# A change to a kernel

A Trainium2 kernel in Tile for eight cores. Each change is traced through the code before it is run; then its result is given, and at the end why.

## The inputs

From the reference program:

~~~python
D_MODEL = 1024
BATCH = 1
SEQ = 512
DEPTH = 2
GRID_W = 64
CTX_LEN = 256
HEAD_DIM = 64
NORM_EPS = 1e-6
ROPE_BASE = 10000.0
POOL_WIDTH = 512
POOL_GROUPS = 4
POOL_WINDOWS = (2, 4, 8, 16)
POOL_GROUP_W = POOL_WIDTH // POOL_GROUPS
NA_HEADS = 8
NA_KH = 8
NA_KW = 16
NA_QC = 16
NA_KC = 32
SWA_HEADS = 8
SWA_KV_HEADS = 2
SWA_WINDOW = 128
SWA_BLOCK = 128
PEER_HEADS = 8
PEER_NKEYS = 128
PEER_EXPERTS = PEER_NKEYS * PEER_NKEYS
PEER_DKEY = 256
PEER_TOPK = 16
PEER_CHUNK = 128
NA_WIDTH = NA_HEADS * HEAD_DIM
SWA_Q_WIDTH = SWA_HEADS * HEAD_DIM
SWA_KV_WIDTH = SWA_KV_HEADS * HEAD_DIM
OFF_KN = 0
OFF_VN = OFF_KN + NA_WIDTH
OFF_KW = OFF_VN + NA_WIDTH
OFF_VW = OFF_KW + SWA_KV_WIDTH
CTX_KV_COLS = OFF_VW + SWA_KV_WIDTH
OFF_QN = CTX_KV_COLS
OFF_QW = OFF_QN + NA_WIDTH
OFF_A = OFF_QW + SWA_Q_WIDTH
OFF_G = OFF_A + POOL_WIDTH
IN_COLS = OFF_G + 3 * D_MODEL
kernel_name = 'hybrid_pool_natten_swa_peer_dit'
_drawn_inputs = setup_float32
def setup_float32(seed: int = 0) -> dict:
    key = jax.random.key(0)
    ks = jax.random.split(key, 24)
    f32 = jnp.float32
    nrm = lambda k, shape, s: jax.random.normal(k, shape, f32) * s
    return {
        'x': nrm(ks[0], (BATCH, SEQ, D_MODEL), 1.0),
        'c': nrm(ks[1], (BATCH, D_MODEL), 1.0),
        'ctx': nrm(ks[2], (BATCH, CTX_LEN, D_MODEL), 1.0),
        'c_ctx': nrm(ks[3], (D_MODEL,), 1.0),
        'ada_w': nrm(ks[4], (DEPTH, D_MODEL, 6 * D_MODEL), D_MODEL ** -0.5),
        'ada_b': nrm(ks[5], (DEPTH, 6 * D_MODEL), 0.02),
        'norm1_g': 1.0 + nrm(ks[6], (DEPTH, D_MODEL), 0.02),
        'norm2_g': 1.0 + nrm(ks[7], (DEPTH, D_MODEL), 0.02),
        'w_in': nrm(ks[8], (DEPTH, D_MODEL, IN_COLS), D_MODEL ** -0.5),
        'pool_w': nrm(ks[9], (DEPTH, POOL_GROUPS, POOL_GROUP_W, POOL_GROUP_W), POOL_GROUP_W ** -0.5),
        'pool_scale': 1.0 + nrm(ks[10], (DEPTH, POOL_WIDTH), 0.1),
        'na_rpb': nrm(ks[11], (DEPTH, NA_HEADS, 2 * NA_KH - 1, 2 * NA_KW - 1), 0.1),
        'swa_sink': nrm(ks[12], (DEPTH, SWA_HEADS), 0.5),
        'w_branch_a': nrm(ks[13], (DEPTH, POOL_WIDTH, D_MODEL), POOL_WIDTH ** -0.5),
        'w_branch_b': nrm(ks[14], (DEPTH, NA_WIDTH, D_MODEL), NA_WIDTH ** -0.5),
        'w_branch_c': nrm(ks[15], (DEPTH, SWA_Q_WIDTH, D_MODEL), SWA_Q_WIDTH ** -0.5),
        'w_out': nrm(ks[16], (DEPTH, D_MODEL, D_MODEL), D_MODEL ** -0.5),
        'peer_wq': nrm(ks[17], (DEPTH, D_MODEL, PEER_HEADS * PEER_DKEY), D_MODEL ** -0.5),
        'peer_keys': nrm(ks[18], (DEPTH, PEER_HEADS, 2, PEER_NKEYS, PEER_DKEY // 2), (PEER_DKEY // 2) ** -0.5),
        'peer_u': nrm(ks[19], (DEPTH, PEER_EXPERTS, D_MODEL), D_MODEL ** -0.5),
        'peer_v': nrm(ks[20], (DEPTH, PEER_EXPERTS, D_MODEL), 0.5),
        'final_g': 1.0 + nrm(ks[21], (D_MODEL,), 0.02),
    }
def setup_float32(seed=0):
    import zlib
    import numpy as np
    out = dict(_drawn_inputs(seed))
    spreads = {}
    factors = {'swa_sink': 8.0, 'final_g': 7.55, 'na_rpb': 2.688}
    for name, (base, spread) in spreads.items():
        noise = np.random.default_rng([zlib.crc32(name.encode()), seed]).standard_normal(out[name].shape)
        drawn = base * np.exp(spread * noise) if base else spread * noise
        out[name] = __import__('jax').numpy.asarray(drawn.astype(out[name].dtype))
    for name, factor in factors.items():
        out[name] = (out[name] * factor).astype(out[name].dtype)
    return out
def setup_inputs():
    return {k: jnp.asarray(v).astype(jnp.bfloat16) for k, v in setup_float32(0).items()}
~~~

## The kernel

This version passes the check below. Parts that the changes do not touch are left out, as marked.

~~~python
import ml_dtypes
import numpy as np
import concourse.bass as bass
from concourse import mybir
from concourse.kernels.custom_comms.mesh import tile_mesh_allgather_device, tile_mesh_alltoall_device
RG = [list(range(8))]
ALL = ("core_a", "core_b", "hbm")
A = mybir.AluOpType
AF = mybir.ActivationFunctionType
X = mybir.AxisListType.X
BF = mybir.dt.bfloat16
F16 = mybir.dt.float16
F32 = mybir.dt.float32
I32 = mybir.dt.int32
U16 = mybir.dt.uint16
EPS = 1e-6
NEG = -1e30
def input_shard_spec():
    return {
        "x": (None, ALL, None),
        "ctx": (None, ALL, None),
        "ada_w": (None, None, ALL),
        "ada_b": (None, ALL),
        "na_rpb": (None, ALL, None, None),
        "swa_sink": (None, ALL),
        "peer_wq": (None, None, ALL),
        "peer_keys": (None, ALL, None, None, None),
        "peer_u": (None, ALL, None),
        "peer_v": (None, ALL, None),
    }
def _consts():
    c = {}
    c["ident"] = np.eye(128, dtype=np.float16)
    c["iota"] = np.tile(np.repeat(np.arange(128, dtype=np.float16), 16)[None], (128, 1))
    c["iota16"] = np.tile(np.tile(np.arange(16, dtype=np.float16), 16)[None], (128, 1))
# ... lines 36 to 45 left out
    R = np.zeros((128, 128), np.float16)
    for m in range(64):
        if m % 32 < 16:
            R[64 + m + 16, 64 + m] = -1
        else:
            R[64 + m - 16, 64 + m] = 1
    c["rot"] = R
# ... lines 53 to 55 left out
    B = np.zeros((31, 127), np.float16)
# ... lines 57 to 61 left out
    cc = np.arange(64)[:, None]
    st = np.clip(cc - 8, 0, 48)
    k = np.arange(64)[None]
    c["cmask"] = np.tile(np.where((k >= st) & (k < st + 16), 0.0, NEG).astype(np.float32), (2, 1))
    bands = np.zeros((8, 128, 5, 144), np.float32)
    for r in range(8):
        w = (2, 4, 8, 16)[r // 2]
        for T, blks in ((512, (0, 1, 3)), (256, (0, 1))):
            for bi, b in enumerate(blks):
                slot = bi if T == 512 else 3 + bi
                for pp in range(128):
                    tp = 128 * b + pp
                    for j in range(144):
                        tt = 128 * b - 8 + j
                        if 0 <= tt < T:
                            lo, hi = min(max(tt - w // 2, 0), T), min(max(tt - w // 2 + w, 0), T)
                            v = (1.0 / (hi - lo)) if lo <= tp < hi else 0.0
                            bands[r, pp, slot, j] = v - (1.0 if tp == tt else 0.0)
    c["band"] = bands.astype(np.float16)
    return c
def kernel(tc, ins, outs):
    nc = tc.nc
    out = outs[0]
    V, S, T, G = nc.vector, nc.scalar, nc.tensor, nc.gpsimd
# ... lines 86 to 89 left out
    with es:
        const = es.enter_context(tc.sbuf_pool(name="const", bufs=1))
        wk = es.enter_context(tc.sbuf_pool(name="wk", bufs=1))
        psS = es.enter_context(tc.psum_pool(name="psS", bufs=2))
        psM = es.enter_context(tc.psum_pool(name="psM", bufs=2))
        psT = es.enter_context(tc.psum_pool(name="psT", bufs=2))
        def mmt(shape, dt=F32):
            return psM.tile(shape, dt, name="pm", tag="pm")
        def trt(shape, dt):
            return psT.tile(shape, dt, name="pt", tag="pt")
        evn = [0]
        def evac(o, i):
            evn[0] += 1
            if evn[0] % 2:
                S.copy(o, i)
            else:
                V.tensor_copy(o, i)
        def load(name, shape, dt, src, pool=const):
            t = pool.tile(shape, dt, name=name)
            nc.sync.dma_start(out=t[:], in_=src)
            return t
        SYNC = mybir.DependencyInfo(mybir.DependencyClass.Sync, mybir.DependencyReason.DATA)
        def dma(o, i, after=None):
            d = nc.sync.dma_start(out=o, in_=i)
            if after is not None:
                tc.add_manual_dep(d.ins, after.ins.name, SYNC, reason="load issued behind an exchange")
            return d
        utp = es.enter_context(tc.sbuf_pool(name="utp", bufs=1))
        rows0 = const.tile([28, 128], BF, name="rows0")
        rows1 = const.tile([48, 128], BF, name="rows1")
        dma(rows0[0:8, :], ins["c"][0].rearrange("(k p) -> k p", p=128))
        dma(rows0[8:16, :], ins["c_ctx"].rearrange("(k p) -> k p", p=128))
        dma(rows0[16:28, :], ins["ada_b"].rearrange("l (k p) -> (l k) p", p=128))
        ident = load("ident", [128, 128], F16, cn["ident"][:])
        xn = wk.tile([96, 1024], BF, name="xn")
        dma(xn[0:64, :], ins["x"][0])
        dma(xn[64:96, :], ins["ctx"][0])
        aw = utp.tile([128, 2, 8, 768], BF, name="aw", tag="vt")
        def load_aw(l, after=None):
            for hf in range(2):
                dma(aw[:, l, 4 * hf:4 * hf + 4, :],
                    ins["ada_w"][l, 512 * hf:512 * hf + 512, :].rearrange("(k p) c -> p k c", p=128), after)
        load_aw(0)
        dma(rows1[0:16, :], ins["norm1_g"].rearrange("l (k p) -> (l k) p", p=128))
# ... lines 134 to 137 left out
        def load_wz(l, which, after=None):
            if l not in wzs:
                wzs[l] = utp.tile([128, 8, 832], BF, name="wz", tag="ut")
            t = wzs[l]
            win = ins["w_in"][l]
            grp = (pid // 4) * 64
            mine = pid * 64
            segs = {"qk": ((0, 1280, 64, mine), (64, 1792, 64, mine), (128, 0, 64, mine), (192, 1024, 64, grp)),
                    "va": ((256, 512, 64, mine), (320, 1152, 64, grp), (384, 2304, 64, mine)),
                    "g0": ((448, 2816, 128, pid * 128),), "g1": ((576, 3840, 128, pid * 128),),
                    "g2": ((704, 4864, 128, pid * 128),)}[which]
            for (a, off, w, sc) in segs:
                dma(t[:, :, a:a + w], win[:, bass.ds(sc + off, w)].rearrange("(k p) c -> p k c", p=128), after)
        load_wz(0, "qk")
        rot = load("rot", [128, 128], F16, cn["rot"][:])
        rope = load("rope", [128, 4, 512], F16, cn["rope"][:])
        identb = const.tile([128, 128], BF, name="identb")
        V.tensor_copy(identb[:], ident[:])
        p = trt([128, 28], BF)
        T.transpose(p[:], rows0[:], identb[0:28, 0:28])
        cols0 = const.tile([128, 28], F32, name="cols0")
        V.tensor_copy(cols0[:], p[:])
        th = const.tile([128, 16], F32, name="th")
        S.activation(th[:], cols0[:, 0:16], AF.Tanh, scale=0.5)
        V.tensor_scalar(out=th[:], in0=th[:], scalar1=0.5, scalar2=0.5, op0=A.mult, op1=A.add)
        sil = const.tile([128, 8, 2], F16, name="sil")
# ... lines 164 to 166 left out
        def ada(l):
            pm = mmt([128, 6, 2])
            for b in range(6):
                for k in range(8):
                    T.matmul(pm[:, b, :], lhsT=aw[:, l, k, 128 * b:128 * b + 128], rhs=sil[:, k, :],
                             start=(k == 0), stop=(k == 7))
            ml = const.tile([128, 6, 2], F32, name="ml%d" % l)
            V.tensor_tensor(out=ml[:], in0=pm[:],
                            in1=cols0[:, 16 + 6 * l:22 + 6 * l].unsqueeze(2).to_broadcast([128, 6, 2]), op=A.add)
            ma = const.tile([128, 8, 12], F32, name="ma%d" % l)
            tile_mesh_allgather_device(tc, ma[:], ml[:].rearrange("p a b -> p (a b)"), "R P F -> S P R F", replica_groups=RG)
            modall[l] = ma[:].rearrange("p r (b v) -> p (r b) v", v=2)
        xT = const.tile([128, 8, 96], F32, name="xT")
        for hf in range(2):
            p = trt([128, 4, 96], BF)
            for k in range(4):
                T.transpose(p[:, k, :], xn[:, 128 * (4 * hf + k):128 * (4 * hf + k) + 128], identb[0:96, 0:96])
            V.tensor_copy(xT[:, 4 * hf:4 * hf + 4, :], p[:])
        ada(0)
        p = trt([128, 48], BF)
        T.transpose(p[:], rows1[:], identb[0:48, 0:48])
        cols1 = const.tile([128, 48], F32, name="cols1")
        V.tensor_copy(cols1[:], p[:])
        onesr = const.tile([1, 128], BF, name="onesr")
        V.memset(onesr[:], 1.0)
        mean = const.tile([128, 128], BF, name="mean")
        V.memset(mean[:], 1.0 / 1024)
        def mods(l):
            m = modall[l]
            r = {}
            for nm, s, g in (("A1", 1, cols1[:, 8 * l:8 * l + 8]), ("A2", 4, cols1[:, 16 + 8 * l:24 + 8 * l])):
                t = wk.tile([128, 8, 2], F32, name=nm, tag=nm)
# ... lines 199 to 201 left out
            t = wk.tile([128, 8, 2], F32, name="G1", tag="G1")
# ... lines 203 to 206 left out
        def rstd(n):
            sq = wk.tile([128, 8, 96], BF, name="sq", tag="sq")
            S.activation(sq[:, 0:5, 0:n], xT[:, 0:5, 0:n], AF.Square)
            V.tensor_tensor(out=sq[:, 5:8, 0:n], in0=xT[:, 5:8, 0:n], in1=xT[:, 5:8, 0:n], op=A.mult)
            pm = mmt([128, 96])
            for k in (5, 6, 7, 0, 1, 2, 3, 4):
                T.matmul(pm[:, 0:n], lhsT=mean[:], rhs=sq[:, k, 0:n], start=(k == 5), stop=(k == 4))
            v = wk.tile([128, 96], F32, name="nv", tag="nv")[:, 0:n]
            y = wk.tile([128, 96], F32, name="ny", tag="ny")[:, 0:n]
            t = wk.tile([128, 96], F32, name="nt", tag="nt")[:, 0:n]
            V.tensor_scalar(out=v, in0=pm[:, 0:n], scalar1=EPS, scalar2=None, op0=A.add)
            V.tensor_scalar(out=t.bitcast(I32), in0=v.bitcast(I32), scalar1=1, scalar2=None, op0=A.logical_shift_right)
            V.tensor_scalar(out=y.bitcast(I32), in0=t.bitcast(I32), scalar1=-1.0, scalar2=float(0x5f3759df), op0=A.mult, op1=A.add)
            for _ in range(2):
                V.tensor_tensor(out=t, in0=y, in1=y, op=A.mult)
                V.scalar_tensor_tensor(out=t, in0=t, scalar=-0.5, in1=v, op0=A.mult, op1=A.mult)
                V.scalar_tensor_tensor(out=y, in0=t, scalar=1.5, in1=y, op0=A.add, op1=A.mult)
            return y
        def norm_mod(n, Am, Bm, o):
            r = rstd(n)
            xa = wk.tile([128, 8, 96], F32, name="xa", tag="xa")
            for (k0, k1) in ((5, 8), (0, 5)):
                V.tensor_tensor(out=xa[:, k0:k1, 0:n], in0=xT[:, k0:k1, 0:n],
                                in1=r.unsqueeze(1).to_broadcast([128, k1 - k0, n]), op=A.mult)
            for k in (5, 0, 6, 1, 7, 2, 3, 4):
                for v, (a, b) in enumerate(((0, 64), (64, n))):
                    if b > a:
                        if k >= 5:
                            S.activation(o[:, k, a:b], xa[:, k, a:b], AF.Identity, scale=Am[:, k, v:v + 1], bias=Bm[:, k, v:v + 1])
                        else:
                            V.tensor_scalar(out=o[:, k, a:b], in0=xa[:, k, a:b], scalar1=Am[:, k, v:v + 1],
                                            scalar2=Bm[:, k, v:v + 1], op0=A.mult, op1=A.add)
        def add_gated(dst, src, g, t0, n, N, w):
            for v, (a, b) in enumerate(((0, 64), (64, N))):
                a, b = max(a, t0), min(b, t0 + n)
                if b > a:
                    tmp = wk.tile([128, 8, 64], F32, name="tmp", tag="tmp", bufs=2)
                    V.tensor_tensor(out=tmp[:, 0:w, 0:b - a], in0=src[:, :, a - t0:b - t0],
                                    in1=g[:, :, v:v + 1].to_broadcast([128, w, b - a]), op=A.mult)
                    V.tensor_tensor(out=dst[:, :, a:b], in0=dst[:, :, a:b], in1=tmp[:, 0:w, 0:b - a], op=A.add)
        wts = {}
        def load_side(l, what, after=None):
            d = wts.setdefault(l, {})
            if what == "br":
                for nm in ("w_branch_a", "w_branch_b", "w_branch_c"):
                    t = wk.tile([128, 4, 128], BF, name=nm, tag=nm)
                    srcw = ins[nm][l, :, bass.ds(pid * 128, 128)]
                    dma(t[:], srcw.rearrange("(g p) c -> p g c", p=128) if nm == "w_branch_a"
                        else srcw.rearrange("(n q) c -> n q c", q=4), after)
                    d[nm] = t
                t = wk.tile([128, 4, 128], BF, name="pw", tag="pw")
                dma(t[:], ins["pool_w"][l].rearrange("g c e -> c g e"), after)
                d["pw"] = t
            elif what == "rp":
                t = wk.tile([15, 31], BF, name="rp", tag="rp")
                dma(t[:], ins["na_rpb"][l, 0], after)
                d["rp"] = t
            else:
                t = wk.tile([128, 8, 256], BF, name="wq", tag="wq")
                dma(t[:], ins["peer_wq"][l].rearrange("(k p) c -> p k c", p=128), after)
                d["wq"] = t
                t = wk.tile([128, 2, 128], BF, name="kn_", tag="kn_")
# ... lines 269 to 271 left out
        for l in range(2):
            last = l == 1
            N = 64 if last else 96
            NT = 8 * N
            with tc.sbuf_pool(name="mix%d" % l, bufs=1) as mx:
                M = mods(l)
                if l == 0:
# ... lines 279 to 281 left out
                    def cload(name, shape, dt, src):
                        t = const.tile(shape, dt, name=name)
                        dma(t[:], src, first)
                        return t
# ... lines 286 to 288 left out
                    sink = const.tile([1, 2], BF, name="sink")
# ... lines 290 to 292 left out
                hT = wk.tile([128, 8, 96], F16, name="hT", tag="hT")
                norm_mod(96, M["A1"], M["B1"], hT)
                hA = wk.tile([128, 8, 8, 96], F16, name="hA", tag="hA")
                tile_mesh_allgather_device(tc, hA[:].rearrange("p r k t -> p r (k t)"), hT[:].rearrange("p k t -> p (k t)"),
                                           "R P F -> S P R F", replica_groups=RG)
                def proj_qk(w):
                    pm = mmt([128, 8, 64])
                    for k in range(8):
                        mi_ = T.matmul(pm[:], lhsT=wa[:, k, 128 * w:128 * w + 128], rhs=hA[:, :, k, 0:64], start=(k == 0), stop=(k == 7))
                        zf.append(mi_)
                    return pm
                zf = []
                def hmain(k):
                    return hA[:, :, k, 0:64]
                def hctx(k):
                    return hA[:, :, k, 64:96]
                QK = mx.tile([128, 2, 768], F16, name="QK")
                for w in range(2):
                    pm = proj_qk(w)
                    raw = mx.tile([128, 512], F16, name="raw", tag="raw", bufs=2)
# ... lines 313 to 315 left out
                    u = mx.tile([128, 512], F16, name="u", tag="u", bufs=2)
# ... lines 317 to 325 left out
                if l == 0:
                    for g in ("g0", "g1", "g2"):
                        load_wz(0, g, z0)
                    band = const.tile([128, 5, 144], F16, name="band")
# ... lines 330 to 333 left out
                def load_un(ch):
                    dma(uns[ch][:], ins["peer_u"][l, 256 * ch:256 * ch + 256, :].rearrange("(e p) d -> p e d", p=128), z0)
                def more_un():
                    ch = len(uns)
                    if ch < 8:
                        uns.append(mx.tile([128, 2, 1024], BF, name="un", tag="un", bufs=6))
                        load_un(ch)
                for _ in range(2):
                    more_un()
                vt_ = mx.tile([128, 6, 3, 64], F16, name="vt_")
                hC = mx.tile([128, 8, 768], F16, name="hC", tag="big")
# ... lines 345 to 353 left out
                gt = mx.tile([128, 3, 8, 96], F16, name="gt")
# ... lines 355 to 364 left out
                wo = mx.tile([128, 8, 1024], BF, name="wo", tag="big")
# ... lines 366 to 370 left out
                if l == 0:
                    load_side(0, "q", z0)
                    iota = const.tile([128, 128, 16], F16, name="iota")
                    dma(iota[:], cn["iota"][:].rearrange("p (j t) -> p j t", t=16), z0)
                    iota16 = const.tile([128, 16, 16], F16, name="iota16")
# ... lines 376 to 378 left out
                rpT = mx.tile([31, 15], BF, name="rpT")
                V.tensor_copy(rpT[:], p[:])
                Tt = mx.tile([128, 14, 64], BF, name="Tt")
# ... lines 382 to 394 left out
                NQ = 512 if last else 768
                obs = [mx.tile([64, 768], F16, name="ob%d" % b) for b in range(3)]
                def softmax(sp, lo, hi, P):
                    nm = mx.tile([128, 1], F32, name="nm", tag="nm", bufs=4)
                    z = mx.tile([128, 1], F32, name="z", tag="z", bufs=4)
                    V.tensor_reduce(out=nm[:], in_=sp[:, lo:hi], axis=X, op=A.max, negate=True)
                    S.activation(P[:, lo:hi], sp[:, lo:hi], AF.Exp, bias=nm[:], accum_out=z[:])
                    V.reciprocal(z[:], z[:])
                    V.tensor_scalar(out=P[:, lo:hi], in0=P[:, lo:hi], scalar1=z[:], scalar2=None, op0=A.mult)
                def attend(br, qi, keys):
                    r0 = 64 * br
                    q0 = 128 * qi
                    sp = psS.tile([128, 1024], F32, name="sp", tag="sp")
                    P = mx.tile([128, 772], F16, name="P", tag="P", bufs=2)
                    return r0, q0, sp, P
                def qk(sp, r0, q0, a, k0, n, stop):
                    T.matmul(sp[:, a:a + n], lhsT=QK[r0:r0 + 64, 0, q0:q0 + 128], rhs=QK[r0:r0 + 64, 1, k0:k0 + n],
                             start=True, stop=stop)
                def pv_(br, P, q0, blocks):
                    nb = len(blocks)
                    pt = trt([128, 6, 128], F16)
                    for i, (a, kt) in enumerate(blocks):
                        T.transpose(pt[:, i, :], P[:, a:a + 128], ident[:])
                    PT = mx.tile([128, 6, 128], F16, name="PT", tag="PT", bufs=2)
                    evac(PT[:, 0:nb, :], pt[:, 0:nb, :])
                    po = mmt([64, 128])
                    for i, (a, kt) in enumerate(blocks):
                        T.matmul(po[:], lhsT=vt_[:, kt, br, :], rhs=PT[:, i, :], start=(i == 0), stop=(i == nb - 1))
                    evac(obs[br][:, q0:q0 + 128], po[:])
                for (nb, t0, slot, q0) in ((4, 0, (0, 1, 1, 2), 0),) + (() if last else ((2, 4, (3, 4), 512),)):
                    pp = mmt([64, 512])
                    for b in range(nb):
                        o = 128 * b
# ... lines 428 to 432 left out
                        for i, (sb_, j0, j1, c0, c1) in enumerate(mm):
                            T.matmul(pp[:, c0:c1], lhsT=vt_[:, t0 + sb_, 2, :], rhs=band[:, slot[sb_], j0:j1],
                                     start=(i == 0), stop=(i == len(mm) - 1))
                    evac(obs[2][:, q0:q0 + 128 * nb], pp[:, 0:128 * nb])
                ogs = {}
                def gather_branch(br):
                    ogb = mx.tile([128, 4, 768], F16, name="og%d" % br)
                    obc = obs[br]
                    if NQ < 768:
                        G.memset(obc[:, NQ:768], 0.0)
                    tile_mesh_allgather_device(tc, ogb[:], obc[:].rearrange_multi_partition("(q p) c -> q p c", p=16),
                                               "R q p c -> S (R p) q c", replica_groups=RG)
                    ogs[br] = ogb
                gather_branch(2)
                for qi in range(4 if last else 6):
                    for br in range(2):
                        if l == 0 and qi == 1 and br == 0:
                            ada(1)
                        r0, q0, sp, P = attend(br, qi, None)
                        if qi < 4 and br == 0:
                            qk(sp, r0, q0, 0, 0, 512, False)
                            T.matmul(sp[:, 0:512], lhsT=identb[:],
                                     rhs=Tt[:, 6 - 2 * qi:14 - 2 * qi, :].rearrange("p a b -> p (a b)"), start=False, stop=True)
                            qk(sp, r0, q0, 512, 512, 256, True)
                            softmax(sp, 0, 768, P)
                            pv_(br, P, q0, [(128 * i, i) for i in range(6)])
                        elif qi < 4:
                            k0, k1 = max(0, qi - 1), min(3, qi + 1)
                            n = 128 * (k1 - k0 + 1)
                            a = 512 - n
                            m0 = 128 * (k0 - qi + 1)
                            qk(sp, r0, q0, a, 128 * k0, n, False)
                            T.matmul(sp[:, a:512], lhsT=identb[:], rhs=swm[:, m0:m0 + n], start=False, stop=True)
                            qk(sp, r0, q0, 512, 512, 256, True)
                            T.matmul(sp[:, 768:769], lhsT=onesr[:], rhs=sink[:, l:l + 1], start=True, stop=True)
                            softmax(sp, a, 769, P)
                            pv_(br, P, q0, [(a + 128 * i, k0 + i) for i in range(k1 - k0 + 1)] + [(512, 4), (640, 5)])
                        else:
                            qk(sp, r0, q0, 512, 512, 256, True)
                            hi = 768
                            if br == 1:
# ... lines 474 to 479 left out
                pwT = mx.tile([128, 4, 128], BF, name="pwT")
                p = trt([128, 4, 128], BF)
                for g in range(4):
                    T.transpose(p[:, g, :], wts[l]["pw"][:, g, :], identb[:])
                evac(pwT[:], p[:])
                sa = mx.tile([128, 4, 128], F16, name="sa")
                for g in range(4):
                    V.tensor_scalar(out=sa[:, g, :], in0=wts[l]["w_branch_a"][:, g, :], scalar1=cols1[:, 32 + 4 * l + g:33 + 4 * l + g],
                                    scalar2=None, op0=A.mult)
                cw = mx.tile([128, 4, 128], F16, name="cw")
                p = mmt([128, 4, 128])
                for g in range(4):
                    for q in range(4):
                        T.matmul(p[32 * g:32 * g + 32, q, :], lhsT=pwT[:, g, q::4], rhs=sa[:, g, :], start=True, stop=True,
                                 tile_position=(0, 32 * g))
                evac(cw[:], p[:])
                ut = utp.tile([128, 8, 16, 128], BF, name="ut", tag="ut")
                def ut_step(ch):
                    for e in range(2):
                        p = trt([128, 8, 128], BF)
                        for k in range(8):
                            T.transpose(p[:, k, :], uns[ch][:, e, 128 * k:128 * k + 128], identb[:])
                        evac(ut[:, :, 2 * ch + e, :], p[:])
                    more_un()
                for ch in range(3):
                    ut_step(ch)
                mT = mx.tile([128, 8, 96], F16, name="mT")
                for b, (wt, og_) in enumerate(((cw, ogs[2]), (wts[l]["w_branch_b"], ogs[0]), (wts[l]["w_branch_c"], ogs[1]))):
                    for (q0, nq, a, e) in ((0, 512, 0, 64),) + (() if last else ((512, 256, 64, 96),)):
                        pm = mmt([128, 512])
                        for q in range(4):
                            T.matmul(pm[:, 0:nq], lhsT=wt[:, q, :], rhs=og_[:, q, q0:q0 + nq], start=(q == 0), stop=(q == 3))
                        pmv = pm[:, 0:nq].rearrange("p (r t) -> p r t", r=8)
                        if b == 0:
                            V.scalar_tensor_tensor(out=mT[:, :, a:e], in0=gt[:, b, :, a:e], scalar=1.0, in1=pmv, op0=A.add, op1=A.mult)
                        else:
                            V.scalar_tensor_tensor(out=gt[:, b, :, a:e], in0=gt[:, b, :, a:e], scalar=1.0, in1=pmv, op0=A.add, op1=A.mult)
                            V.tensor_tensor(out=mT[:, :, a:e], in0=mT[:, :, a:e], in1=gt[:, b, :, a:e], op=A.add)
                mA = mx.tile([128, 8, 96], F16, name="mA")
                if last:
                    V.memset(mT[:, :, 64:96], 0.0)
                tile_mesh_alltoall_device(tc, mA[:], mT[:], replica_groups=RG)
                for ch in range(3, 6):
                    ut_step(ch)
                for hf in range(2):
                    pm = mmt([128, 4, 128])
                    for b in range(4):
                        for k in range(8):
                            T.matmul(pm[:, b, 0:N], lhsT=wo[:, k, 512 * hf + 128 * b:512 * hf + 128 * b + 128], rhs=mA[:, k, 0:N],
                                     start=(k == 0), stop=(k == 7))
                    add_gated(xT[:, 4 * hf:4 * hf + 4, :], pm, M["G1"][:, 4 * hf:4 * hf + 4, :], 0, N, N, 4)
                hT = wk.tile([128, 8, 96], F16, name="hT", tag="hT")
                norm_mod(N, M["A2"], M["B2"], hT)
                if last:
                    V.memset(hT[:, :, 64:96], 0.0)
                hA = wk.tile([128, 8, 8, 96], F16, name="hA", tag="hA")
                tile_mesh_allgather_device(tc, hA[:].rearrange("p r k t -> p r (k t)"), hT[:].rearrange("p k t -> p (k t)"),
                                           "R P F -> S P R F", replica_groups=RG)
                for ch in range(6, 8):
                    ut_step(ch)
            with tc.sbuf_pool(name="peer%d" % l, bufs=1) as pe:
                NCH = N // 16
                wq, kn_ = wts[l]["wq"], wts[l]["kn"]
                kT = pe.tile([128, 2, 128], BF, name="kT")
                p = trt([128, 2, 128], BF)
                for a in range(2):
                    T.transpose(p[:, a, :], kn_[:, a, :], identb[:])
                V.tensor_copy(kT[:], p[:])
                NH = 1 if last else 2
                RH = 8 // NH
                qT = pe.tile([128, 2, NCH, 8, 16], F16, name="qT")
                q0i = None
                for a in range(2):
                    for hf in range(NH):
                        pm = mmt([128, RH, N])
                        for k in range(8):
                            mi_ = T.matmul(pm[:], lhsT=wq[:, k, 128 * a:128 * a + 128], rhs=hA[:, RH * hf:RH * hf + RH, k, 0:N],
                                           start=(k == 0), stop=(k == 7))
                            q0i = q0i or mi_
                        evac(qT[:, a, :, RH * hf:RH * hf + RH, :].rearrange("p c r t -> p r c t"),
                             pm[:].rearrange("p r (c t) -> p r c t", t=16))
                vt = utp.tile([128, 16, 1024], BF, name="vt", tag="vt")
# ... lines 562 to 564 left out
                m8 = pe.tile([128, NCH, 2, 16], F32, name="m8")
                mi = pe.tile([128, NCH, 2, 16], U16, name="mi")
                mf = pe.tile([128, NCH, 2, 16], F16, name="mf")
                b8 = pe.tile([128, NCH, 16], F32, name="b8")
                ge = pe.tile([128, NCH, 16], F32, name="ge")
                bi = pe.tile([128, NCH, 16], U16, name="bi")
                bj = pe.tile([128, NCH, 2, 16], U16, name="bj")
                bf_ = pe.tile([128, NCH, 2, 16], F16, name="bf_")
                pk = pe.tile([128, NCH, 3, 16], F16, name="pk")
                zz = pe.tile([128, NCH], F32, name="zz")
                gl = pe.tile([128, 16, 8, N], F16, name="gl")
                rAs, o2s, wrs, sds = {}, {}, {}, {}
                def r1(c):
                    ps = mmt([128, 2, 128])
                    for a in range(2):
                        T.matmul(ps[:, a, :], lhsT=qT[:, a, c].rearrange("p r t -> p (r t)"), rhs=kT[:, a, :], start=True, stop=True)
                    sc = pe.tile([128, 2, 128], F32, name="sc", tag="sc", bufs=2)
                    S.copy(sc[:], ps[:])
                    s2 = pe.tile([128, 2, 128], F32, name="s2", tag="s2", bufs=1)
                    for a in range(2):
                        V.max(m8[:, c, a, 0:8], sc[:, a, :])
                        V.max_index(mi[:, c, a, 0:8], m8[:, c, a, 0:8], sc[:, a, :])
                        V.match_replace(out=s2[:, a, :], in_to_replace=m8[:, c, a, 0:8], in_values=sc[:, a, :], imm_value=-3e38)
                        V.max(m8[:, c, a, 8:16], s2[:, a, :])
                        V.max_index(mi[:, c, a, 8:16], m8[:, c, a, 8:16], s2[:, a, :])
                    cd = pe.tile([128, 16, 16], F32, name="cd", tag="cd", bufs=1)
                    V.tensor_tensor(out=cd[:], in0=m8[:, c, 0, :].unsqueeze(2).to_broadcast([128, 16, 16]),
                                    in1=m8[:, c, 1, :].unsqueeze(1).to_broadcast([128, 16, 16]), op=A.add)
                    cdf = cd[:].rearrange("p a b -> p (a b)")
                    c2 = pe.tile([128, 256], F32, name="c2", tag="c2", bufs=1)
                    V.max(b8[:, c, 0:8], cdf)
                    V.match_replace(out=c2[:], in_to_replace=b8[:, c, 0:8], in_values=cdf, imm_value=-3e38)
                    V.max(b8[:, c, 8:16], c2[:])
                    V.tensor_tensor(out=ge[:, c, :], in0=b8[:, c, :], in1=b8[:, c, 0:1].to_broadcast([128, 16]), op=A.subtract)
                    V.max_index(bi[:, c, 0:8], b8[:, c, 0:8], cdf)
                    V.max_index(bi[:, c, 8:16], b8[:, c, 8:16], c2[:])
                def r2(c):
                    S.activation(ge[:, c, :], ge[:, c, :], AF.Tanh, scale=0.5)
                    V.tensor_copy(mf[:, c], mi[:, c])
                    V.tensor_scalar(out=bj[:, c, 0, :], in0=bi[:, c, :], scalar1=4, scalar2=None, op0=A.logical_shift_right)
                    V.tensor_scalar(out=bj[:, c, 1, :], in0=bi[:, c, :], scalar1=15, scalar2=None, op0=A.bitwise_and)
                    V.tensor_copy(bf_[:, c], bj[:, c])
                    for a in range(2):
                        oh = pe.tile([128, 16, 16], F16, name="oh", tag="oh", bufs=2)
                        V.tensor_tensor(out=oh[:], in0=iota16[:], in1=bf_[:, c, a, :].unsqueeze(2).to_broadcast([128, 16, 16]), op=A.is_equal)
                        V.tensor_tensor(out=oh[:], in0=oh[:], in1=mf[:, c, a, :].unsqueeze(1).to_broadcast([128, 16, 16]), op=A.mult)
                        with nc.allow_low_precision(reason="one nonzero term per sum: exact"):
                            V.tensor_reduce(out=pk[:, c, a, :], in_=oh[:], axis=X, op=A.add)
                    g = ge[:, c, :]
                    V.tensor_scalar(out=g, in0=g, scalar1=-1.0, scalar2=1.0, op0=A.mult, op1=A.add)
                    V.reciprocal(g, g)
                    V.tensor_scalar(out=g, in0=g, scalar1=2.0, scalar2=-1.0, op0=A.mult, op1=A.add)
                    V.tensor_reduce(out=zz[:, c:c + 1], in_=g, axis=X, op=A.add)
                    V.reciprocal(zz[:, c:c + 1], zz[:, c:c + 1])
                    V.tensor_scalar(out=pk[:, c, 2, :], in0=g, scalar1=zz[:, c:c + 1], scalar2=None, op0=A.mult)
                    p = trt([16, 3, 128], F16)
                    for a in range(3):
                        T.transpose(p[:, a, :], pk[:, c, a, :], ident[:])
                    rt = pe.tile([16, 8, 3, 16], F16, name="rt", tag="rt", bufs=2)
                    S.copy(rt[:].rearrange("p s a t -> p a s t"), p[:].rearrange("p a (s t) -> p a s t", t=16))
                    rA = pe.tile([128, 3, 16], F16, name="rA", tag="rA", bufs=3)
                    tile_mesh_alltoall_device(tc, rA[:].rearrange("p a t -> p (a t)"), rt[:].rearrange("p s a t -> p s (a t)"),
                                              "R p S f -> S (R p) f", replica_groups=RG)
                    rAs[c] = rA
                def o(c):
                    o2 = pe.tile([128, 2, 128, 16], F16, name="o2", tag="o2", bufs=2)
                    def bc(a):
                        return rAs[c][:, a, :].unsqueeze(1).to_broadcast([128, 128, 16])
                    V.tensor_tensor(out=o2[:, 1], in0=iota[:], in1=bc(0), op=A.is_equal)
                    V.tensor_tensor(out=o2[:, 1], in0=o2[:, 1], in1=bc(2), op=A.mult)
                    V.tensor_tensor(out=o2[:, 0], in0=iota[:], in1=bc(1), op=A.is_equal)
                    o2s[c] = o2
                def w(c):
                    o2 = o2s[c]
                    ws = pe.tile([128, 8, 16, 16], F16, name="ws", tag="ws", bufs=2)
                    for t4 in range(4):
                        p = mmt([128, 4, 128])
                        for t in range(4):
                            T.matmul(p[:, t, :], lhsT=o2[:, 0, :, 4 * t4 + t], rhs=o2[:, 1, :, 4 * t4 + t], start=True, stop=True)
                        evac(ws[:].rearrange("p s i t -> p (s i) t")[:, :, 4 * t4:4 * t4 + 4], p[:].rearrange("p t i -> p i t"))
                    wr = pe.tile([128, 8, 16, 16], F16, name="wr", tag="wr", bufs=4)
                    tile_mesh_alltoall_device(tc, wr[:].rearrange("p r i t -> p r (i t)"), ws[:].rearrange("p s i t -> p s (i t)"), replica_groups=RG)
                    wrs[c] = wr
                def u(e):
                    pm = psS.tile([128, 2, 512], F32, name="sp", tag="sp")
                    for hf in range(NH):
                        for k in range(8):
                            T.matmul(pm[:, hf, 0:RH * N].rearrange("p (r t) -> p r t", r=RH), lhsT=ut[:, k, e, :],
                                     rhs=hA[:, RH * hf:RH * hf + RH, k, 0:N], start=(k == 0), stop=(k == 7))
                    S.activation(gl[:, e, :, :].rearrange("p (h r) t -> p h (r t)", h=NH), pm[:, 0:NH, 0:RH * N], AF.Gelu)
                def g(c):
                    t0 = 16 * c
                    V.tensor_tensor(out=wrs[c][:], in0=wrs[c][:], in1=gl[:, :, :, t0:t0 + 16].rearrange("p e r t -> p r e t"), op=A.mult)
                vf = {}
                def v(c):
                    t0 = 16 * (c % 2)
                    if c % 2 == 0:
                        sds[c // 2] = pe.tile([128, 8, 8, 32], F16, name="sd", tag="sd", bufs=2)
                    sd = sds[c // 2]
                    pm = psS.tile([128, 8, 128], F32, name="sp", tag="sp")
                    for hf in range(2):
                        for d in range(4 * hf, 4 * hf + 4):
                            for e in range(16):
                                m_ = T.matmul(pm[:, d, :].rearrange("p (r t) -> p r t", r=8), lhsT=vt[:, e, 128 * d:128 * d + 128],
                                              rhs=wrs[c][:, :, e, :], start=(e == 0), stop=(e == 15))
                                vf.setdefault(c, m_)
                        evac(sd[:, :, 4 * hf:4 * hf + 4, t0:t0 + 16].rearrange("p s d t -> p d s t"),
                             pm[:, 4 * hf:4 * hf + 4, :].rearrange("p d (s t) -> p d s t", t=16))
                def x(q):
                    rd = pe.tile([128, 8, 8, 32], F16, name="rd", tag="rd", bufs=1)
                    tile_mesh_alltoall_device(tc, rd[:].rearrange("p r d t -> p r (d t)"), sds[q][:].rearrange("p s d t -> p s (d t)"), replica_groups=RG)
                    pm = mmt([128, 8, 32])
                    for r in range(8):
                        T.matmul(pm[:], lhsT=ident[:], rhs=rd[:, r], start=(r == 0), stop=(r == 7))
                    add_gated(xT, pm, M["G2"], 32 * q, 32, N, 8)
                def n1(c):
                    f = vf[c]
                    if c == 0:
                        load_wz(1, "qk", f)
                        load_side(1, "rp", f)
                    elif c == 1:
                        load_wz(1, "va", f)
                        load_side(1, "br", f)
                    elif c == 2:
                        load_side(1, "q", f)
                        load_wz(1, "g0", f)
                    elif c == 3:
                        load_wz(1, "g1", f)
                        load_wz(1, "g2", f)
                fn = {"r": r1, "s": r2, "o": o, "w": w, "u": u, "g": g, "v": v, "x": x, "n": n1}
                order = ("r0 u0 u1 s0 r1 u2 u3 s1 u4 u5 o0 r2 u6 u7 w0 s2 u8 u9 o1 r3 u10 w1 s3 u11 u12 o2 r4 u13 u14 w2 u15 "
                         "g0 s4 v0 n0 g1 o3 r5 s5 w3 v1 n1 g2 x0 o4 v2 n2 w4 g3 v3 n3 x1 o5 w5 g4 v4 g5 v5 x2") if not last else (
                         "r0 u0 u1 s0 r1 u2 u3 u4 s1 u5 o0 r2 u6 u7 u8 s2 w0 u9 u10 o1 r3 u11 u12 s3 w1 u13 u14 u15 o2 "
                         "g0 v0 w2 g1 o3 v1 x0 w3 g2 v2 g3 v3 x1")
                for st in order.split():
                    fn[st[0]](int(st[1:]))
        with tc.sbuf_pool(name="fin", bufs=1) as fp:
            r = rstd(64)
            xa = fp.tile([128, 8, 64], F32, name="xa2")
            V.tensor_tensor(out=xa[:], in0=xT[:, :, 0:64], in1=cols1[:, 40:48].unsqueeze(2).to_broadcast([128, 8, 64]), op=A.mult)
            yT = fp.tile([128, 8, 64], BF, name="yT")
            V.tensor_tensor(out=yT[:], in0=xa[:], in1=r.unsqueeze(1).to_broadcast([128, 8, 64]), op=A.mult)
            yn = fp.tile([64, 1024], BF, name="yn")
            p = trt([64, 8, 128], BF)
            for k in range(8):
                T.transpose(p[:, k, :], yT[:, k, :], identb[:])
            evac(yn[:], p[:].rearrange("p a b -> p (a b)"))
            yA = fp.tile([64, 8, 1024], BF, name="yA")
            tile_mesh_allgather_device(tc, yA[:], yn[:], "R P F -> S P R F", replica_groups=RG)
            nc.sync.dma_start(out=out[0].rearrange("(r t) d -> t r d", r=8), in_=yA[:])
~~~

## The check

Each version is built for the chip and then run in the instruction-level simulator with its race detector on. The run must end, and the outputs must be finite and agree with the reference within bounds. A version can fail by a data race, a semaphore race, a deadlock, NaN or inf, wrong values, a read of memory that it has not written, or a refusal by the build. The simulator fills memory that was never written with NaN and refuses most reads of bytes that still belong to an earlier tile. Tile gives a tile its slot at its first write; tiles of one tag take their slots in the order in which the code first writes them, while other ready work may be reordered; a deadlock over slots is found when the kernel is built.

## Change 1, to the kernel above

~~~diff
--- before.py
+++ after.py
@@ -14,6 +14,8 @@
 I32 = mybir.dt.int32
 U16 = mybir.dt.uint16
 EPS = 1e-6
+ET = mybir.EngineType
+MANUAL = {ET.PE, ET.Activation, ET.DVE, ET.Pool}
 NEG = -1e30
 def input_shard_spec():
     return {
@@ -121,7 +123,7 @@
         dma(rows0[8:16, :], ins["c_ctx"].rearrange("(k p) -> k p", p=128))
         dma(rows0[16:28, :], ins["ada_b"].rearrange("l (k p) -> (l k) p", p=128))
         ident = load("ident", [128, 128], F16, cn["ident"][:])
-        xn = wk.tile([96, 1024], BF, name="xn")
+        xn = wk.tile([96, 1024], BF, name="xn", tag="hA")
         dma(xn[0:64, :], ins["x"][0])
         dma(xn[64:96, :], ins["ctx"][0])
         aw = utp.tile([128, 2, 8, 768], BF, name="aw", tag="vt")
@@ -574,12 +576,15 @@
                 zz = pe.tile([128, NCH], F32, name="zz")
                 gl = pe.tile([128, 16, 8, N], F16, name="gl")
                 rAs, o2s, wrs, sds = {}, {}, {}, {}
-                def r1(c):
+                scs = {}
+                def k0(c):
                     ps = mmt([128, 2, 128])
                     for a in range(2):
                         T.matmul(ps[:, a, :], lhsT=qT[:, a, c].rearrange("p r t -> p (r t)"), rhs=kT[:, a, :], start=True, stop=True)
-                    sc = pe.tile([128, 2, 128], F32, name="sc", tag="sc", bufs=2)
-                    S.copy(sc[:], ps[:])
+                    scs[c] = pe.tile([128, 2, 128], F32, name="sc", tag="sc", bufs=4)
+                    S.copy(scs[c][:], ps[:])
+                def r1(c):
+                    sc = scs[c]
                     s2 = pe.tile([128, 2, 128], F32, name="s2", tag="s2", bufs=1)
                     for a in range(2):
                         V.max(m8[:, c, a, 0:8], sc[:, a, :])
@@ -598,8 +603,9 @@
                     V.tensor_tensor(out=ge[:, c, :], in0=b8[:, c, :], in1=b8[:, c, 0:1].to_broadcast([128, 16]), op=A.subtract)
                     V.max_index(bi[:, c, 0:8], b8[:, c, 0:8], cdf)
                     V.max_index(bi[:, c, 8:16], b8[:, c, 8:16], c2[:])
+                def t(c):
+                    S.activation(ge[:, c, :], ge[:, c, :], AF.Tanh, scale=0.5)
                 def r2(c):
-                    S.activation(ge[:, c, :], ge[:, c, :], AF.Tanh, scale=0.5)
                     V.tensor_copy(mf[:, c], mi[:, c])
                     V.tensor_scalar(out=bj[:, c, 0, :], in0=bi[:, c, :], scalar1=4, scalar2=None, op0=A.logical_shift_right)
                     V.tensor_scalar(out=bj[:, c, 1, :], in0=bi[:, c, :], scalar1=15, scalar2=None, op0=A.bitwise_and)
@@ -617,6 +623,7 @@
                     V.tensor_reduce(out=zz[:, c:c + 1], in_=g, axis=X, op=A.add)
                     V.reciprocal(zz[:, c:c + 1], zz[:, c:c + 1])
                     V.tensor_scalar(out=pk[:, c, 2, :], in0=g, scalar1=zz[:, c:c + 1], scalar2=None, op0=A.mult)
+                def r3(c):
                     p = trt([16, 3, 128], F16)
                     for a in range(3):
                         T.transpose(p[:, a, :], pk[:, c, a, :], ident[:])
@@ -638,10 +645,10 @@
                     o2 = o2s[c]
                     ws = pe.tile([128, 8, 16, 16], F16, name="ws", tag="ws", bufs=2)
                     for t4 in range(4):
-                        p = mmt([128, 4, 128])
+                        p = mmt([128, 4, 128]) if t4 < 2 else trt([128, 4, 128], F32)
                         for t in range(4):
                             T.matmul(p[:, t, :], lhsT=o2[:, 0, :, 4 * t4 + t], rhs=o2[:, 1, :, 4 * t4 + t], start=True, stop=True)
-                        evac(ws[:].rearrange("p s i t -> p (s i) t")[:, :, 4 * t4:4 * t4 + 4], p[:].rearrange("p t i -> p i t"))
+                        S.copy(ws[:].rearrange("p s i t -> p (s i) t")[:, :, 4 * t4:4 * t4 + 4], p[:].rearrange("p t i -> p i t"))
                     wr = pe.tile([128, 8, 16, 16], F16, name="wr", tag="wr", bufs=4)
                     tile_mesh_alltoall_device(tc, wr[:].rearrange("p r i t -> p r (i t)"), ws[:].rearrange("p s i t -> p s (i t)"), replica_groups=RG)
                     wrs[c] = wr
@@ -668,7 +675,7 @@
                                 m_ = T.matmul(pm[:, d, :].rearrange("p (r t) -> p r t", r=8), lhsT=vt[:, e, 128 * d:128 * d + 128],
                                               rhs=wrs[c][:, :, e, :], start=(e == 0), stop=(e == 15))
                                 vf.setdefault(c, m_)
-                        evac(sd[:, :, 4 * hf:4 * hf + 4, t0:t0 + 16].rearrange("p s d t -> p d s t"),
+                        S.copy(sd[:, :, 4 * hf:4 * hf + 4, t0:t0 + 16].rearrange("p s d t -> p d s t"),
                              pm[:, 4 * hf:4 * hf + 4, :].rearrange("p d (s t) -> p d s t", t=16))
                 def x(q):
                     rd = pe.tile([128, 8, 8, 32], F16, name="rd", tag="rd", bufs=1)
@@ -691,13 +698,15 @@
                     elif c == 3:
                         load_wz(1, "g1", f)
                         load_wz(1, "g2", f)
-                fn = {"r": r1, "s": r2, "o": o, "w": w, "u": u, "g": g, "v": v, "x": x, "n": n1}
-                order = ("r0 u0 u1 s0 r1 u2 u3 s1 u4 u5 o0 r2 u6 u7 w0 s2 u8 u9 o1 r3 u10 w1 s3 u11 u12 o2 r4 u13 u14 w2 u15 "
-                         "g0 s4 v0 n0 g1 o3 r5 s5 w3 v1 n1 g2 x0 o4 v2 n2 w4 g3 v3 n3 x1 o5 w5 g4 v4 g5 v5 x2") if not last else (
-                         "r0 u0 u1 s0 r1 u2 u3 u4 s1 u5 o0 r2 u6 u7 u8 s2 w0 u9 u10 o1 r3 u11 u12 s3 w1 u13 u14 u15 o2 "
-                         "g0 v0 w2 g1 o3 v1 x0 w3 g2 v2 g3 v3 x1")
-                for st in order.split():
-                    fn[st[0]](int(st[1:]))
+                fn = {"k": k0, "r": r1, "t": t, "s": r2, "T": r3, "o": o, "w": w, "u": u, "g": g, "v": v, "x": x, "n": n1}
+                order = ("k0 k1 u0 k2 k3 r0 u1 k4 k5 t0 s0 r1 u2 T0 t1 s1 r2 u3 u4 T1 t2 o0 s2 r3 u5 u6 w0 u7 T2 t3 o1 s3 r4 "
+                         "u8 u9 w1 u10 T3 t4 o2 s4 r5 u11 u12 w2 u13 T4 t5 s5 u14 u15 T5 o3 g0 w3 v0 n0 g1 o4 w4 v1 n1 "
+                         "g2 o5 w5 v2 n2 g3 x0 v3 n3 g4 v4 x1 g5 v5 x2") if not last else (
+                         "k0 k1 u0 k2 k3 r0 u1 t0 s0 r1 u2 u3 T0 u4 t1 s1 r2 u5 u6 T1 u7 t2 o0 s2 r3 u8 u9 w0 u10 T2 u11 u12 "
+                         "t3 s3 u13 T3 o1 u14 u15 w1 g0 v0 o2 g1 w2 v1 o3 w3 g2 v2 g3 x0 v3 x1")
+                with tc.manual_schedule(engines=MANUAL):
+                    for st in order.split():
+                        fn[st[0]](int(st[1:]))
         with tc.sbuf_pool(name="fin", bufs=1) as fp:
             r = rstd(64)
             xa = fp.tile([128, 8, 64], F32, name="xa2")
~~~

### Trace

1. Hunks in order.
 - Header: adds `ET` and `MANUAL`, the set of PE, Activation, DVE and Pool.
 - `xn`: moves to tag `hA` in `wk` (bufs=1).
 - `r1` is split. `k0(c)` holds the score matmuls and the `S.copy` into `scs[c]`; tag `sc` goes from 2 to 4 slots; `r1` reads `scs[c]`.
 - The tanh on `ge[:, c, :]` moves from `r2` into `t(c)`.
 - The transposes, `rt` and the exchange into `rA` move from `r2` into `r3(c)`.
 - `w`: PSUM tiles for `t4` 2 and 3 come from `trt` in F32; the evacuation is always `S.copy`.
 - `v`: the evacuation is always `S.copy`.
 - `fn` gains `k`, `t`, `T`; both order strings are new; the loop runs under `tc.manual_schedule(engines=MANUAL)`.

2. Does `xn` share its slot safely with `hA`? `xn` is 1024 x 2 = 2048 bytes per partition on 96 partitions; `hA` is 8 x 8 x 96 x 2 = 12288 bytes. Two DMAs write `xn` in full, the `xT` transposes read it, and no later read is printed. The first `hA` is written by the allgather after `norm_mod`, which reads `xT`, which came from those transposes. The loads and transposes of `xn` need nothing from `hA`, so no cycle arises there.

3. Space: `xn` no longer takes its own 2048 bytes, and two more `sc` slots add 2 x 2 x 128 x 4 = 2048 bytes. Growth is nil in `wk` plus `pe`.

4. PSUM in `w`: `trt([128, 4, 128], F32)` is 512 x 4 = 2048 bytes, one bank, equal to the `[128, 8, 128]` BF tiles of the same tag. Banks: `psS` 2 x 2, `psM` 2, `psT` 2, eight in all, unchanged. Matmul output into F32 PSUM and a ScalarE copy to F16 SBUF are legal. Each of the four matmuls uses start and stop on its own 128 columns, so clearing the bank's bits does not lose any partial sum.

5. Names: do the new functions `k0` and `t` clash? The attention loop assigns `k0` as an int, but the `def k0` follows it in each layer and `fn` is built after that. `rstd`, `mods` and `load_side` assign their own local `t`, and `w` has a local loop `t`. The key `"T"` is a dictionary string; inside `r3`, `T.transpose` is still the engine. Each use resolves to the intended object.

6. Data under the split: `r2` writes `pk[:, c, ...]`, `r3` reads it; `kc` precedes `rc`, `tc` follows `rc` and precedes `sc` (stage s) for every chunk. `T0` follows `s0`, `o0` follows `T0`. In the layer 0 string, `r5` precedes `t5`, `s5` and `T5`, then `o5`. No stage reads a value whose producer comes later in the text.

7. Slots of the later tags in layer 0, with the issue order fixed to code order on the four engines. `o2` has 2 slots: stage `o2` reuses the slot of chunk 0, last read by `w0`, which stands earlier; `o3`, `o4` and `o5` stand after `w1`, `w2` and `w3`. `rA` has 3: `T3` comes after `o0`, `T4` after `o1`, `T5` after `o2`. `wr` has 4: `w4` comes after `v0`, `w5` after `v1`. `sd` has 2: the third is first written by `v4`, after `x0`. All of these close.

8. Now `sc`, 4 slots, in layer 0 with `NCH = 96 // 16 = 6`. The string starts `k0 k1 u0 k2 k3 r0 u1 k4 k5 t0 s0 r1`. `k0` to `k3` fill slots 0 to 3. `r0` reads chunk 0 on VectorE (`V.max`, `V.max_index`, `V.match_replace`), so its slot frees and `k4` takes it. `k5` writes a sixth tile: who has released a slot? Chunks 1, 2 and 3 are read by `r1`, `r2` and `r3` stages in the order string, all of which stand after `k5`; chunk 4 was just written. So `S.copy(scs[5][:], ps[:])` must wait until stage `r1` has read chunk 1.

9. Can `r1` run before that copy? Stage `r1` is VectorE work and stands behind `s0` in the string. `s0` is the function `r2(0)`, whose lines `g = ge[:, c, :]` and `V.tensor_scalar(out=g, in0=g, scalar1=-1.0, ...)` read the tanh result. That result is written by `t0`: `S.activation(ge[:, c, :], ..., AF.Tanh, scale=0.5)`, a ScalarE instruction that stands right after the copy of `k5`. The Trainium skill's PSUM page says the ScalarE and VectorE queues are strict FIFO, so an issued instruction cannot be passed by one behind it.

10. The ring is therefore: copy of `k5` (ScalarE) waits for stage `r1` (VectorE); stage `r1` stands behind `s0` (VectorE); `s0` waits for `t0` (ScalarE); `t0` stands behind the copy of `k5`. Would an ordering freedom break it? Without `manual_schedule` the scheduler could emit `t0` ahead of the blocked copy, but Activation and DVE are both in `MANUAL`, whose evident purpose is to keep these engines in the order written. Could the copy find another slot? Only four exist and all are held: chunks 1 to 4.

11. Layer 1 for comparison: `NCH = 4`, stages `k0` to `k3` fill the four slots and no fifth write occurs, so the ring is special to layer 0. Layer 0 runs first, however, and the builder lays out both.

12. `mods`, `load_side` and `_consts` are partly left out; none of their missing lines touches `sc` or the `t`, `s`, `r` order.

13. Weighing: the PSUM, name, space and other slot questions close. The `sc` ring in layer 0 is met on every schedule that keeps the written order on ScalarE and VectorE, so the forecast is a deadlock over slots, found at the build. The residual doubt is only whether `manual_schedule` keeps that order strictly.

Verdict before the run: it deadlocks (chance of passing: 5 in 100).

### Result

The version deadlocked.

~~~text
concourse.bass_interp.DeadlockException: Deadlock detected!
Tile sc_1591 (needed by I-1592, InstTensorCopy from kernel.py::585) is waiting for a slot of tag 'sc' (without tag= or offset=, a tile's tag is its name) of pool 'peer0' (bufs=4); all of that tag's slots are held by sc_1515, sc_1538, sc_1543, sc_1586.
If the tiles on a line above must be live at the same time, raise bufs= for their tag or give some of them another tag.
Core 0, ins I-1593, InstActivation from kernel.py::607 deadlocked waiting for instruction I-1592, InstTensorCopy from kernel.py::585 to start in instruction I-1593
Core 0, ins I-1606, InstTensorScalarPtr from kernel.py::620 deadlocked waiting for instruction I-1593, InstActivation from kernel.py::607 to complete in instruction I-1606
Core 0, ins I-1607, InstReciprocal from kernel.py::621 deadlocked waiting for instruction I-1606, InstTensorScalarPtr from kernel.py::620 to complete in instruction I-1607
Core 0, ins I-1608, InstTensorScalarPtr from kernel.py::622 deadlocked waiting for instruction I-1607, InstReciprocal from kernel.py::621 to complete in instruction I-1608
Core 0, ins I-1609, InstTensorReduce from kernel.py::623 deadlocked waiting for instruction I-1608, InstTensorScalarPtr from kernel.py::622 to complete in instruction I-1609
Core 0, ins I-1610, InstReciprocal from kernel.py::624 deadlocked waiting for instruction I-1609, InstTensorReduce from kernel.py::623 to complete in instruction I-1610
Core 0, ins I-1611, InstTensorScalarPtr from kernel.py::625 deadlocked waiting for instruction I-1610, InstReciprocal from kernel.py::624 to complete in instruction I-1611
Core 0, ins I-1611, InstTensorScalarPtr from kernel.py::625 deadlocked waiting for instruction I-1608, InstTensorScalarPtr from kernel.py::622 to complete in instruction I-1611
Core 0, ins I-1613, InstMax from kernel.py::590 deadlocked waiting for instruction I-1611, InstTensorScalarPtr from kernel.py::625 to start in instruction I-1613
[cut]
~~~

## Trying a fix

Steps 8 to 10 found this ring: I-1592, line 585, is the copy of `k5`; the four holders, sc_1515 to sc_1586, are chunks 1 to 4; I-1593 is `t0`, I-1613 a `V.max` of `r1`. The copy needs `r1` ahead; moving `k5` costs no space, unlike `bufs=5`.

~~~diff
--- before.py
+++ after.py
@@ -700,5 +700,5 @@
                         load_wz(1, "g2", f)
                 fn = {"k": k0, "r": r1, "t": t, "s": r2, "T": r3, "o": o, "w": w, "u": u, "g": g, "v": v, "x": x, "n": n1}
-                order = ("k0 k1 u0 k2 k3 r0 u1 k4 k5 t0 s0 r1 u2 T0 t1 s1 r2 u3 u4 T1 t2 o0 s2 r3 u5 u6 w0 u7 T2 t3 o1 s3 r4 "
+                order = ("k0 k1 u0 k2 k3 r0 u1 k4 t0 s0 r1 k5 u2 T0 t1 s1 r2 u3 u4 T1 t2 o0 s2 r3 u5 u6 w0 u7 T2 t3 o1 s3 r4 "
                          "u8 u9 w1 u10 T3 t4 o2 s4 r5 u11 u12 w2 u13 T4 t5 s5 u14 u15 T5 o3 g0 w3 v0 n0 g1 o4 w4 v1 n1 "
                          "g2 o5 w5 v2 n2 g3 x0 v3 n3 g4 v4 x1 g5 v5 x2") if not last else (
~~~

With `k5` behind `r1`, its copy waits only for chunk 1's reads, and `t0`, `s0` and `r1` all stand ahead of it; `k5` still precedes `r5`. No buffer grows and layer 1 is untouched. The remaining risk is a second fault hidden so far: another wait under the fixed order of the four engines, notably Pool with the exchanges, or a space limit. The counts of `rA`, `o2`, `wr`, `sd` and the PSUM tags close, so passing is likely. Chance of passing: 87 in 100.

The patched version passed the check.

The run confirms that with `k5` behind `r1` layer 0 builds and the check finds no later fault; the patched version was not run on a chip. The patch cures the fault. It moves the scores of chunk 5 three stages later, still well ahead of `r5`, and keeps the split. Raising `bufs` for `sc` is another place, at 1024 bytes per slot. "waits only for chunk 1's reads" holds for the slot: the copy also waits for its own two matmuls.

## Why change 1 failed

Under a fixed order on each engine, the release that a write to a full tag needs must not itself depend on that write or on anything behind it on its engine. Dependences run through data, through slots and through the work that stands ahead on each engine. A reader on another engine may stand later in the code if no such chain leads back to the write. Here the chain leads back through `s0` and `t0`. The rule rests on the slot line and the engine waits of the message and on `bufs=4` with `MANUAL`. Before the change, `r1` held the copy and the reads of its chunk together, so with two slots each tile's readers were written before the next chunk's copy, and the scheduler was free to emit the tanh first.

On a chip. The build stops while the instructions are being ordered, so no program exists and nothing reaches a chip.

The trace in hindsight. The forecast was right, by the true cause. Steps 8 to 10 decided it, and they hold.

The counts hold when redone: 2048 bytes for `xn`, 2048 bytes for two more `sc` slots, eight PSUM banks, six chunks in layer 0 and four in layer 1.

Step 10 rested on the "evident purpose" of `MANUAL`, a guess about `manual_schedule`. The message settles it: the tanh waits for the copy "to start". The doubt left open in step 13 is thereby closed. The pass of the patched version agrees with steps 2 to 7, which found no fault.

To carry over. When a change splits a producer from its consumer and fixes the engines' order, count for each tag the writes issued before each release. Where a release stands later in the code than the write that waits for it, follow what the release needs, through data, through slots and through each engine's order, and check that nothing on that path stands at or behind the write on its engine. Placing the release ahead of the write, as the patch does, is the simple way to be sure.
